# A change to a kernel

A Trainium2 kernel in Tile. Each change is traced through the code before it is run; then its result is given, and at the end why.

## The inputs

From the reference program:

~~~python
D_MODEL = 1024
BATCH = 1
SEQ = 512
DEPTH = 2
GRID_W = 64
CTX_LEN = 256
MLA_HEADS = 8
MLA_NOPE = 64
MLA_ROPE = 32
MLA_V = 64
MLA_QK = MLA_NOPE + MLA_ROPE
MLA_WIDTH = MLA_HEADS * MLA_V
Q_RANK = 256
KV_RANK = 128
SC_WIDTH = 256
SC_K = 3
CF_WIDTH = 256
CF_K = 31
D_MIX = MLA_WIDTH + SC_WIDTH + CF_WIDTH
IN_SPLITS = (Q_RANK, KV_RANK, MLA_ROPE, MLA_WIDTH, SC_WIDTH, SC_WIDTH, SC_WIDTH, SC_WIDTH, 2 * CF_WIDTH, CF_WIDTH)
D_IN = Q_RANK + KV_RANK + MLA_ROPE + MLA_WIDTH + 4 * SC_WIDTH + 3 * CF_WIDTH
ROPE_THETA = 10000.0
Q_BLOCK = 128
EPS = 1e-6
LN_EPS = 1e-5
DEPTH_2 = 1
HEAD_DIM = 64
N_HEADS_DIL = 8
N_HEADS_FOX = 8
D_DIL = N_HEADS_DIL * HEAD_DIM
D_FOX = N_HEADS_FOX * HEAD_DIM
D_MIX_2 = D_DIL + D_FOX
D_IN_2 = 3 * D_DIL + 3 * D_FOX + N_HEADS_FOX
DILATED_BRANCHES = ((128, 1), (512, 4), (2048, 16))
SEG = 128
BLOCK_Q = 128
N_BUCKETS = 32
MAX_DISTANCE = 2048
N_GROUPS = 4
EXPERTS_PER_GROUP = 8
N_EXPERTS = N_GROUPS * EXPERTS_PER_GROUP
D_EXPERT = 256
def setup_inputs(seed=0):
    out = dict(first_inputs(seed))
    for name, value in second_inputs(seed + 1).items():
        if name != "x":
            out[name + "_2"] = value
    return out
def setup_inputs(seed=0):
    import zlib
    import numpy as np
    out = dict(_drawn_inputs(seed))
    spreads = {}
    factors = {'q_norm_w': 8.0,
     'kv_norm_w': 5.466,
     'q_head_norm_w': 8.0,
     'k_head_norm_w': 8.0,
     'cf_conv_b': 3.1,
     'cf_ln_w': 4.962,
     'cf_ln_b': 4.354,
     'cf_pw_b': 3.43,
     'out_norm_dil_2': 4.054,
     'out_norm_fox_2': 3.52,
     'ffn_norm_2': 3.076,
     'b_router_group_2': 8.0,
     'b_router_expert_2': 8.0,
     'final_norm_2': 2.739}
    for name, (base, spread) in spreads.items():
        noise = np.random.default_rng([zlib.crc32(name.encode()), seed]).standard_normal(out[name].shape)
        drawn = base * np.exp(spread * noise) if base else spread * noise
        out[name] = __import__('jax').numpy.asarray(drawn.astype(out[name].dtype))
    for name, factor in factors.items():
        out[name] = (out[name] * factor).astype(out[name].dtype)
    return out
~~~

## The kernel

This version passes the check below. Parts that the changes do not touch are left out, as marked.

~~~python
import math
from contextlib import ExitStack
import numpy as np
import concourse.bass as bass
import concourse.tile as tile
from concourse import mybir
from concourse.masks import make_identity
F32 = mybir.dt.float32
F32R = mybir.dt.float32r
I32 = mybir.dt.int32
U32 = mybir.dt.uint32
AF = mybir.ActivationFunctionType
OP = mybir.AluOpType
AX = mybir.AxisListType
D = 1024
T = 512
TC = 256
N_IN = 2720
N_IN2 = 3080
H = 8
NE = 32
DE = 256
EPS = 1e-6
LN_EPS = 1e-5
SM1 = 96 ** -0.5
UNIT = 1040
EV1 = (1, 0)
EV2 = (1, 0)
EVV = (1, 0)
PTC = 3
PS2 = (3, 2, 2)
FV = (0, 0, 0, 1)
FT = ((0, 2, 1), (2, 3, 3), (3, 4, 3))
HB = 2
def host_constants():
    f = np.float32
    rows = T // 64
    pr = np.repeat(np.arange(rows, dtype=f), 64)
    pc = np.tile(np.arange(64, dtype=f), rows)
    inv = (f(10000.0) ** (-np.arange(8, dtype=f) / f(8))).astype(f)
    ang = np.concatenate([pr[:, None] * inv, pc[:, None] * inv], axis=-1).astype(f)
    cos, sin = np.cos(ang).astype(f), np.sin(ang).astype(f)
    rope = np.stack([np.concatenate([cos, cos], -1), np.concatenate([sin, sin], -1)], 1)
    d = np.arange(1024) - 512
    dist = np.maximum(d, 0)
    d32 = np.maximum(dist, 1).astype(f)
    large = 16 + (np.log(d32 / f(16)) / f(math.log(2048 / 16)) * f(16)).astype(np.int32)
    bucket = np.where(dist < 16, dist, np.minimum(large, 31))
    n = (d <= 128).astype(int) + (d % 4 == 0) + (d % 16 == 0)
    ok = (d >= 0) & (n > 0)
    onehot = np.zeros((33, 1024), f)
    onehot[bucket, np.arange(1024)] = 1.0
    onehot[32] = np.where(ok, np.log(np.maximum(n, 1)), -1e30)
    onehot = onehot[:, ::-1].copy()
    return {"k_rope": rope.reshape(T, 64).astype(f), "k_bucket": onehot}
class Fill:
    def __init__(self, gens):
        self.gens, self.ready, self.debt = list(gens), [], 0.0
    def run(self, cost):
        self.debt += cost
        while self.debt > 0 and (self.gens or self.ready):
            while len(self.ready) < 3 and self.gens:
                g = self.gens.pop(0)
                next(g)
                self.ready.append(g)
            c = next(self.ready[0], None)
            if c is None:
                self.ready.pop(0)
            else:
                self.debt -= c
    def level(self):
        self.debt = min(self.debt, 2.0)
TA, TB, PB, LNS = 3, 2, 4, 0.75
FP = (0.9, 0.9)
FF = (0.3, 0.2, 0.3)
PTB = 3
# ... lines 77 to 88 stand in the diff
HACT = (2, 3)
OORD = (4, 5, 0, 1, 6, 7, 2, 3)
class K:
    def __init__(self, tc, I, out, dbg=None):
        self.tc, self.nc, self.I, self.out, self.dbg = tc, tc.nc, I, out, dbg or {}
        self.es = ExitStack()
        self.nlo = 0
        self.single = False
    def pool(self, name, side=None, space=None, reuse="tile"):
        kw = {}
        if side:
            kw["side"] = side
        if space is not None:
            kw["space"] = space
        if space is not bass.MemoryType.DRAM:
            kw["reuse_waits"] = reuse
        return self.tc.alloc_tile_pool(name=name, bufs=1, **kw)
    def setup(self):
        nc = self.nc
        self.cp = self.pool("const")
        self.wp = self.pool("wpool")
        self.ps = self.pool("psum", space=bass.MemoryType.PSUM)
        self.dr = self.pool("dram", space=bass.MemoryType.DRAM)
        self.sp = self.pool("small")
        cp = self.cp
        self.ident = cp.tile([128, 128], F32, name="ident")
        make_identity(nc, self.ident)
        self.identr = cp.tile([128, 128], F32R, name="identr")
        nc.vector.tensor_copy(self.identr, self.ident)
        self.ones = cp.tile([128, 128], F32, name="ones")
        nc.vector.memset(self.ones, 1.0 / 256)
    def pa(self, name="pa"):
        return self.ps.tile([128, 1024], F32, name=name, tag="A", bufs=2)
    def second_banks(self):
        self.ps.release()
        self.ps = self.pool("psum2", space=bass.MemoryType.PSUM)
        self.single = True
    def pb(self, name="pb"):
        return self.ps.tile([128, 512], F32, name=name, tag="A", bufs=PS2[0]) if self.single else self.pa(name)[:, :512]
    def ph(self, name="ph"):
        if self.single:
            return self.pb(name), self.pb(name)
        p = self.pa(name)
        return p[:, :512], p[:, 512:]
    def pt(self, name="ptr"):
        return self.ps.tile([128, 512], F32, name=name, tag="T", bufs=PS2[1] if self.single else 2)
    def pc(self, name="pc"):
        return self.ps.tile([128, 512], F32, name=name, tag="C", bufs=PS2[2] if self.single else 1)
    def po(self, name="po"):
        return self.ps.tile([128, 512], F32, name=name, tag="O", bufs=1)
    def p1(self, name="p1"):
        self.np1 = getattr(self, "np1", 0) + 1
        return self.po(name) if self.np1 % 2 else self.pc(name)
    def lo_engine(self, w=None):
        nc = self.nc
        self.nlo += 1
        return nc.vector
    def split(self, hi, lo, src, eng=None):
        nc = self.nc
        nc.scalar.activation(hi, src, AF.Copy)
        return (eng or nc.vector).tensor_tensor(lo, src, hi.bitcast(F32), op=OP.subtract)
    def evac(self, out, src, pat):
        self.nev = getattr(self, "nev", 0) + 1
        if pat[self.nev % len(pat)]:
            self.nc.scalar.activation(out, src, AF.Copy)
        else:
            self.nc.vector.tensor_copy(out, src)
    def wraw(self, src, ring=None):
        raw = (ring or self.wp).tile([128, UNIT], F32, name="wraw", tag="raw", bufs=8 if ring else 4)
        r3 = raw[:, :1024].rearrange("p (a b) -> p a b", a=2)
        self.nc.sync.dma_start(r3, src)
        return r3
    def wunit(self, src, shape, q=None, eng=None, pool=None, tag=None, ring=None, later=None):
        nc, wp = self.nc, ring or self.wp
        n = int(np.prod(shape[1:]))
        P = shape[0]
        raw = wp.tile([128, UNIT], F32, name="wraw", tag="raw", bufs=8 if ring else 4)
        if pool is not None:
            hi = pool.tile([128, n], F32R, name="whi", tag=tag + "h", bufs=1)
            lo = pool.tile([128, n], F32R, name="wlo", tag=tag + "l", bufs=1)
# ... lines 169 to 189 left out
    def rsq(self, out, src, scale, eps, pool=None):
# ... lines 191 to 195 left out
        V.tensor_scalar(h, src, -0.5 * scale, -0.5 * eps, op0=OP.mult, op1=OP.add)
# ... lines 197 to 205 left out
    def vectors(self, vp, first):
        nc, I, cp = self.nc, self.I, self.cp
        rows = lambda a: a.rearrange("(j p) -> j p", p=128)
# ... lines 209 to 224 left out
        if first:
            v = load("vec0", [rows(I[n][l]) for n in ("b_mod", "norm_w") for l in range(2)])
# ... lines 227 to 230 left out
        v = [load("vec3", [rows(I[n][0]) for n in ("attn_norm_2", "out_norm_dil_2", "out_norm_fox_2", "ffn_norm_2")])]
        for l in range(2):
            v.append(load(f"vec{l + 1}", [I["cf_conv_w"][l].rearrange("k (i p) -> (k i) p", p=128),
                                          I["sc_conv_w"][l].rearrange("k (i p) -> (k i) p", p=128)] +
                          [rows(I[n][l]) for n in ("cf_conv_b", "cf_ln_w", "cf_ln_b", "cf_pw_b")] +
# ... lines 236 to 248 left out
    def cond(self):
# ... lines 250 to 254 left out
        nc.scalar.activation(th, cc, AF.Tanh, scale=0.5)
# ... lines 256 to 260 left out
    def mod_part(self, l, part, pool, bank, ring=None):
# ... lines 262 to 264 left out
        def piece(s, j):
# ... lines 266 to 277 left out
            if j == 6:
                rows = pool.tile([128, 256], F32, name="mrow", tag="mrow", bufs=2)
                nc.scalar.activation(rows, p[:, :256], AF.Copy)
                p = self.pt("pcol")[:, :256]
                for k in range(2):
                    nc.tensor.transpose(p[:, k * 128:(k + 1) * 128], rows[:, k * 128:(k + 1) * 128], self.ident)
# ... lines 284 to 293 left out
    def mod_gate(self, l, outs):
        nc = self.nc
        for s, o in enumerate(outs):
            for hf in range(2):
# ... lines 298 to 302 left out
                nc.scalar.activation(o[:, hf * 512:(hf + 1) * 512], p, AF.Copy)
# ... lines 304 to 314 left out
    def make_h(self, pool, tiles, hT, col, sc, sh):
        nc = self.nc
        for q in range(2):
# ... lines 318 to 323 left out
            for k in range(4):
                c = q * 4 + k
                if k in HACT:
                    nc.scalar.activation(hf[:, k, :], p[:, k, :], AF.Identity, scale=sc[:, c:c + 1],
# ... lines 328 to 334 left out
            nc.scalar.activation(hi, hf, AF.Copy)
            nc.vector.tensor_tensor(lo, hf, hi.bitcast(F32), op=OP.subtract)
            yield
    def turn_h(self, pair):
        nc = self.nc
        for q in range(2):
# ... lines 341 to 346 left out
            if q:
                nc.scalar.activation(o, p, AF.Copy)
            else:
                nc.vector.tensor_copy(o, p)
    def scale_h(self, pair, hT, col, sc, sh):
        nc = self.nc
        for q in range(2):
# ... lines 354 to 359 left out
            nc.scalar.activation(hi, f, AF.Copy)
# ... lines 361 to 364 left out
    def latents(self, l, hT, wl, ts):
# ... lines 366 to 369 left out
        for a, t in enumerate(ts):
# ... lines 371 to 378 left out
            nc.scalar.activation(L[:, c0:416], p[:, :n], AF.Copy)
            sq = tr.tile([128, 768], F32, name="sq", tag="sq", bufs=2)
            if doq:
                nc.scalar.activation(sq[:, :256], L[:, 0:256], AF.Square, scale=0.5 ** 0.5, accum_out=ss[:, 0, a:a + 1])
# ... lines 383 to 391 left out
    def layer(self, l, hT, wl):
# ... lines 393 to 437 left out
        def gate2(g):
            def evac(p, c, n):
                nc.scalar.activation(g[:, c:c + n], p, AF.Tanh, scale=0.5)
# ... lines 441 to 448 left out
        def cf_a(i):
# ... lines 450 to 454 left out
            def evac(p, c, n):
                nc.scalar.activation(z[:, zo[c] + 15:zo[c] + 15 + n], p, AF.Copy)
            yield from cm(1952 + i * 128, evac, self.p1)
        def cf_g(i):
            z, th = zs[i], tmp("thc")
            def evac(p, c, n):
                nc.scalar.activation(th[:, c:c + n], p, AF.Tanh, scale=0.5)
# ... lines 462 to 480 left out
        def sc_in(i):
# ... lines 482 to 486 left out
            def evac(p, c, n):
                o = 514 if c else 1
                nc.scalar.activation(u[:, o:o + n], p, AF.Copy)
# ... lines 490 to 515 left out
        def norm_conv():
# ... lines 517 to 542 left out
            for i in range(2):
                nc.vector.tensor_tensor(d[i], d[i], prs[:, :NTOK], op=OP.mult)
                th = za[i][:, :NTOK]
                nc.scalar.activation(th, d[i], AF.Tanh, scale=lnh[:, 0, i:i + 1], bias=lnh[:, 1, i:i + 1])
                nc.vector.tensor_scalar(d[i], d[i], lnw[:, i:i + 1], lnb[:, i:i + 1], op0=OP.mult, op1=OP.add)
                nc.vector.scalar_tensor_tensor(d[i], th, 1.0, d[i], op0=OP.add, op1=OP.mult)
            for i in range(2):
                yield
                y = za[i]
                for c, n in ((0, 512), (512, 256)):
# ... lines 553 to 557 left out
                    nc.scalar.activation(y[:, c:c + n], p, AF.Identity, scale=0.25, bias=pwh[:, i:i + 1])
# ... lines 559 to 561 left out
        parts = {}
        parts[0] = self.qkv_cT(0, *lat[0][:2], tr, qnw, kvnw, last)
        for t in range(len(lat), 6, 2):
            self.latents(l, hT, wl, (t, t + 1))
        for t in range(6):
            if t < 5:
                parts[t + 1] = self.qkv_cT(t + 1, *lat[t + 1][:2], tr, qnw, kvnw, last)
            self.qkv_tile(l, t, lat[t][0], lat[t][2], parts[t], tr, qtm, ktm, vtm, tabs, last)
# ... lines 570 to 652 left out
    def rowscale(self, v, n, scale, eps):
        nc, sp = self.nc, self.sp
        rs = sp.tile([128, 8], F32, name="rsf", bufs=1)
        self.rsq(rs[:, :n], v, scale, eps)
# ... lines 657 to 675 left out
    def qkv_tile(self, l, t, L, kss, cT, tr, qtm, ktm, vtm, tabs, last):
# ... lines 677 to 688 left out
        nc.scalar.activation(kt[:, :, 0:64], pkv[:, :, 0:64], AF.Copy)
        nc.scalar.activation(vs, pkv[:, :, 64:128], AF.Copy)
        nc.sync.dma_start(vtm[t].rearrange("p (h n) -> p h n", h=8), vs)
        if doq:
# ... lines 693 to 697 left out
            nc.scalar.activation(qt, pq[:, :768].rearrange("p (h n) -> p h n", h=8), AF.Copy)
# ... lines 699 to 733 left out
    def mla_prep(self, h, ap, qtm, ktm, vtm, qk, last):
# ... lines 735 to 745 left out
        def pieces():
            for nm, raw, t0, t1, jj in todo:
# ... lines 748 to 752 left out
                c = slice(t0 * 128, t1 * 128)
                pp = p[:96, :(t1 - t0) * 128]
                nc.scalar.activation(hi[:, c], pp, AF.Copy, scale=w)
# ... lines 756 to 758 left out
    def mla_scores(self, qkv, g, ap):
# ... lines 760 to 763 left out
        for t in (2 * g, 2 * g + 1):
# ... lines 765 to 769 left out
            S = pS[:, :768 - k0]
            P = ap.tile([128, 768], F32, name="P", tag="P", bufs=PB)[:, :768 - k0]
            nm = sp.tile([128, 1], F32, name="nm", bufs=4)
            nc.vector.tensor_reduce(nm, S, axis=AX.X, op=OP.max, negate=True)
            nc.vector.tensor_scalar(nm, nm, SM1, None, op0=OP.mult)
            l = sp.tile([128, 1], F32, name="ll", bufs=4)
            nc.scalar.activation(P, S, AF.Exp, bias=nm, scale=SM1, accum_out=l)
# ... lines 777 to 780 left out
    def mla_out(self, h, g, qkv, Ps, ap, oa):
# ... lines 782 to 814 left out
        nc.scalar.activation(t, pO[64:128], AF.Copy)
# ... lines 816 to 983 left out
    def values(self, half, ts, hT, vst, z=None):
# ... lines 985 to 991 left out
        parts = ((0, 256), (256, 520)) if half else ((0, 512),)
        for t in ts:
            ps = self.ph("pv2") if half else (self.pb("pv2"),)
            for i, (c0, c1) in enumerate(parts):
# ... lines 996 to 1008 left out
    def second_attention(self, hT):
# ... lines 1010 to 1034 left out
        nc.scalar.activation(e, e, AF.Exp, scale=-1.0)
# ... lines 1036 to 1045 left out
        cs = bp.tile([8, 512], F32, name="cs")
        nc.vector.tensor_scalar(cs, p[:8], -1.0, None, op0=OP.mult)
        cd = self.dr.tile([8, 512], F32, name="cd")
        nc.sync.dma_start(cd, cs)
        qk = [[None, None] for _ in range(8)]
        def proj(g, a):
# ... lines 1052 to 1061 left out
            nc.scalar.activation(hi, p, AF.Copy, scale=s)
# ... lines 1063 to 1083 left out
        def pair(g, o):
# ... lines 1085 to 1089 left out
            nc.scalar.activation(hi, o, AF.Copy, scale=w)
# ... lines 1091 to 1147 left out
    def head_scores(self, g, e, qk, cd):
# ... lines 1149 to 1161 left out
        p2, p3, p1 = (self.pb("pS2") for _ in range(3))
# ... lines 1163 to 1182 left out
    def head_out(self, g, e, Ps, vst, oh):
# ... lines 1184 to 1196 left out
        def pv(j, x):
            r = slice(0, 64) if j in (0, 3) else slice(64, 128)
# ... lines 1199 to 1211 left out
        nc.scalar.activation(o[:, 128:], pO[64:128, 128:], AF.Copy)
        nc.scalar.activation(o[:, :128], pO[0:64, :128], AF.Copy)
        nc.vector.tensor_tensor(o[:, 128:], pO[0:64, 128:], o[:, 128:], op=OP.add)
    def second_out(self):
# ... lines 1216 to 1221 left out
        self.wsl = self.ep.tile([128, 32 + NX], F32, name="wsl")
        self.scat = self.ep.tile([128, 32 + NX], U32, name="scat")
        self.tok = self.ep.tile([128, 32 + NX], U32, name="tok")
        self.exinfo = self.ep.tile([1, 1 + NX], I32, name="exinfo")
        self.order = self.ep.tile([1, NE - AH], I32, name="order")
# ... lines 1227 to 1231 left out
        def tile(t):
# ... lines 1233 to 1256 left out
            nc.scalar.activation(h3, x.rearrange("p (c k) -> p k c", k=8), AF.Copy, scale=rs)
# ... lines 1258 to 1279 left out
        R["before"] = c.tile([128, 128], F32R, name="before")
        V.tensor_scalar(R["before"], jp, 0.0, None, op0=OP.is_gt)
# ... lines 1282 to 1324 left out
        nc.tensor.matmul(pr[:, 0:32], R["before"], both[:, t], start=(t == 0), stop=True)
# ... lines 1326 to 1333 left out
    def tables_of(self, pos, c0, n, c, name):
# ... lines 1335 to 1340 left out
        i = V.tensor_tensor(self.tok[:, c0:c0 + n], pf, ez, op=OP.add)
        V.tensor_copy(self.scat[:, c0:c0 + n], pf)
        return i
    def weights_of(self, w, c0, n):
        self.nc.vector.tensor_scalar(self.wsl[:, c0:c0 + n], w, 0.5, None, op0=OP.mult)
    def route_weights(self, c):
# ... lines 1347 to 1368 left out
        ws = c.tile([128, NE - AH], F32, name="wsort")
        self.take(ws, R["wpos"][:, AH:])
        self.weights_of(ws, AH, NE - AH)
    def route_end(self):
# ... lines 1373 to 1376 left out
        self.wd = [self.ex_wd(self.ws[2][e]) for e in range(WH)]
    def sort_experts(self, c):
        nc, R = self.nc, self.R
        V = nc.vector
        n = NE - AH
        big = lambda name: c.tile([128, 1024], F32, name=name, tag="ys", bufs=4)[:, :n * n].rearrange("p (a b) -> p a b", a=n)
# ... lines 1383 to 1400 left out
        take(o, R["io"][:, AH:NE])
        V.tensor_copy(self.order, o[0:1])
        ps = c.tile([128, n], F32, name="psort")
        take(ps, R["pos"][:, AH:NE])
        self.tables_of(ps, AH, n, c, "s")
    def route_extra(self, c):
# ... lines 1407 to 1409 left out
        cap = c.tile([128, 32], F32, name="cap")
        V.memset(cap[:, :AH], 128.0)
        k = cap[:, AH:]
        V.memset(k, float(TIERS[-1][1]))
        for (lim, x), (_, y) in zip(TIERS, TIERS[1:]):
            f = c.tile([128, NE - AH], F32, name="tier", tag="tier", bufs=2)
# ... lines 1416 to 1418 left out
        V.tensor_tensor(over, R["run"], cap, op=OP.subtract)
# ... lines 1420 to 1440 left out
        V.tensor_tensor(x, oh, cap[:, None, None, :].to_broadcast([128, 4, 2, 32]), op=OP.mult)
# ... lines 1442 to 1477 left out
        for w in (g, u):
            v = w.rearrange("(p k) n -> p k n", k=8)
            for j in range(2):
                if i % 5 == 4:
                    r = self.wp.tile([128, UNIT], F32, name="wraw", tag="raw", bufs=4)[:, :1024]
                    r = r.rearrange("p (k n) -> p k n", k=4)
                else:
                    r = self.eraw("eraw", 4, 256)
                nc.sync.dma_start(r, v[:, 4 * j:4 * j + 4, :])
                gu.append(r)
                yield
    def ex_load(self, i, g, u):
        gu = []
        for _ in self.ex_loads(i, g, u, gu):
            pass
        return gu
    def ex_wd(self, d):
        wd = []
        for k in range(2):
            t = self.wp.tile([128, UNIT], F32R, name="w" + "hl"[k], tag=("whi", "wlo")[k], bufs=4).bitcast(F32)[:, :1024]
            self.nc.sync.dma_start(t, d[k * 128:(k + 1) * 128, :])
            wd.append(t)
        return wd
    def turn8(self, out, x, n=128, early=False):
        nc = self.nc
        if n <= 64:
            p = self.pt("pturn").rearrange("p (k n) -> p k n", k=8)[:, :, :n]
            ps = [p[:, 0:4], p[:, 4:8]]
        else:
            ps = [p.rearrange("p (k n) -> p k n", k=4)[:, :, :n] for p in self.ph("pturn")]
        for k in range(8):
            nc.tensor.transpose(ps[k // 4][:, k % 4, :], x[:n, k * 128:(k + 1) * 128], self.ident[:n, :n])
        nc.scalar.activation(out[:, 0:4], ps[0], AF.Copy)
        if early:
            nc.scalar.activation(out[:, 4:8], ps[1], AF.Copy)
        else:
            nc.vector.tensor_copy(out[:, 4:8], ps[1])
    def ex_x(self, tokcol, xg, mp, n=128, early=False):
        nc = self.nc
        nc.gpsimd.indirect_dma_start(out=xg[:n], out_offset=None, in_=self.h2d[:, :],
                                     in_offset=bass.IndirectOffsetOnAxis(ap=tokcol[:n], axis=0),
                                     bounds_check=511, oob_is_err=False)
        m = 128 if n > 64 else 64
        x = mp.tile([128, 8, 128], F32, name="exT", tag="exT", bufs=2)[:, :, :m]
        self.turn8(x, xg, m, early)
        return x
    def ex_gu(self, gu, x, mp):
        p = self.pc("pgu").rearrange("p (s c n) -> p s c n", s=2, c=2)
        for s in range(2):
            for c in range(2):
                for k in range(8):
                    self.last = self.nc.tensor.matmul(p[:, s, c, :], gu[2 * s + k // 4][:, k % 4, c * 128:(c + 1) * 128],
                                                      x[:, k, :], start=(k == 0), stop=(k == 7))
        return self.ex_act(p, mp)
    def ex_half(self, gu, x, mp):
        p = self.pc("pgu")
        for s in range(2):
            for k in range(8):
                r = slice(k % 2 * 64, k % 2 * 64 + 64)
                self.nc.tensor.matmul(p[r, s * 256:s * 256 + 256], x[:, k, :], gu[2 * s + k // 4][:, k % 4, :],
                                      start=(k < 2), stop=(k > 5))
        g = mp.tile([128, 512], F32, name="eg", tag="eg", bufs=2)
        self.nc.scalar.activation(g, p, AF.Copy)
        return g
    def ex_fold(self, g, mp):
        p = self.pt("pfold")[:, :256].rearrange("p (s c n) -> p s c n", s=2, c=2)
        for s in range(2):
            for c in range(2):
                j = (2 * s + c) * 128
                self.nc.tensor.matmul(p[:, s, c, :], g[:, j:j + 128], self.fold, start=True, stop=True)
        return self.ex_act(p, mp)
    def ex_act(self, p, mp):
        nc = self.nc
        h = mp.tile([128, 2, 128], F32, name="eh", tag="eh", bufs=3)[:, :, :p.shape[3]]
        nc.scalar.activation(h, p[:, 0], AF.Tanh, scale=0.5)
        nc.vector.scalar_tensor_tensor(h, h, 1.0, p[:, 0], op0=OP.add, op1=OP.mult)
        nc.vector.tensor_tensor(h, p[:, 1], h, op=OP.mult)
        return h
    def ex_down(self, wd, h, py):
        for s in range(2):
# ... lines 1558 to 1577 stand in the diff
            self.nc.scalar.activation(hi, p, AF.Copy, scale=w)
            self.nc.vector.scalar_tensor_tensor(lo, p, w, hi.bitcast(F32), op0=OP.mult, op1=OP.subtract)
    def ex_scatter(self, ys, scatcol, n=128):
        return self.nc.gpsimd.indirect_dma_start(out=self.yd[:, :],
                                                 out_offset=bass.IndirectOffsetOnAxis(ap=scatcol[:n], axis=0),
                                                 in_=ys, in_offset=None, bounds_check=1023, oob_is_err=False)
    def ex_select(self, sel, tokcol, b, n, mp):
        f = mp.tile([128, 1], F32, name="tokf", tag="tokf", bufs=2)[:n]
        self.nc.vector.tensor_copy(f, tokcol[:n])
        for t in range(4):
            self.nc.vector.tensor_scalar(sel[b:b + n, t * 128:(t + 1) * 128], self.R["io"][:n], 128.0 * t, f,
                                         op0=OP.add, op1=OP.is_equal)
    def ex_add(self, sel, parts, t):
        for p, c in zip(self.ph("psel"), (slice(0, 512), slice(512, 1024))):
            for k in range(2):
                self.nc.tensor.matmul(p, sel[:, t * 128:(t + 1) * 128], parts[k][:, c], start=(k == 0), stop=(k == 1))
            x = self.xk[:, t, c]
            self.nc.vector.tensor_tensor(x, p, x, op=OP.add)
    def finish(self, add):
        nc = self.nc
        raw = self.eraw
        fs = raw("fs")[:, :8].rearrange("p (a t) -> p a t", a=2)
        os = []
        for t in range(4):
            add(t)
            x = self.xk[:, t, :]
            o = raw("fo")
            nc.scalar.activation(o, x, AF.Square, accum_out=fs[:, 0, t:t + 1])
            if not FV[t]:
                nc.gpsimd.tensor_tensor(o, x, self.fin, op=OP.mult)
            os.append(o)
            for a, b, at in FT:
                if at != t:
                    continue
                self.rsq(fs[:, 1, a:b], fs[:, 0, a:b], 1.0 / D, EPS)
                for u in range(a, b):
                    o, rs = os[u], fs[:, 1, u:u + 1]
                    if FV[u]:
                        nc.vector.scalar_tensor_tensor(o, self.xk[:, u, :], rs, self.fin, op0=OP.mult, op1=OP.mult)
                    else:
                        nc.scalar.activation(o, o, AF.Copy, scale=rs)
                    nc.sync.dma_start(self.out[0, u * 128:(u + 1) * 128, :], o)
    def moe(self):
        nc, I, sp, tc = self.nc, self.I, self.sp, self.tc
        xk = self.xk
        mp = self.pool("moe")
        xgs = [mp.tile([128, 1024], F32, name=f"xg{i}") for i in range(2)]
        for x in xgs:
            nc.gpsimd.memset(x, 0.0)
        ws, sc = self.ws, []
        U, Dn, X, Hs, at = dict(enumerate(self.ahead)), dict(enumerate(self.wd)), {}, {}, {}
        cap = [128 if e < AH else next(c for n, c in TIERS if e - AH < n) for e in range(NE)]
        def w_of(i, e):
            if e < AH:
                return ws[i][e]
            if e not in at:
                at[e] = nc.values_load(self.order[0:1, e - AH:e - AH + 1], engines=[mybir.EngineType.SP], min_val=AH,
                                       max_val=NE - 1)
            return ws[i][bass.ds(at[e], 1)].rearrange("o a b -> (o a) b")
        def load(e):
            if e + WH < NE:
                Dn[e + WH] = self.ex_wd(w_of(2, e + WH))
            if e + AH < NE:
                U[e + AH] = self.ex_load(e + AH, w_of(0, e + AH), w_of(1, e + AH))
        def xin(e):
            if e < NE:
                X[e] = self.ex_x(self.tok[:, e:e + 1], xgs[e % 2], mp, cap[e], e < 2)
        xin(0)
        with tc.issue_after(self.tabled.ins):
            self.sort_experts(mp)
        self.fold = mp.tile([128, 64], F32, name="fold")
        for i in range(2):
            nc.vector.tensor_copy(self.fold[64 * i:64 * i + 64], self.ident[64 * i:64 * i + 64, 64 * i:64 * i + 64])
        G = {}
        def gu(e):
            if cap[e] > 64:
                Hs[e] = self.ex_gu(U[e], X[e], mp)
            else:
                G[e] = self.ex_half(U[e], X[e], mp)
        def fold(e):
            if cap[e] <= 64:
                Hs[e] = self.ex_fold(G[e], mp)
        def scatter(e):
            ys = mp.tile([128, 1024], F32, name="ys", tag="ys", bufs=4)[:cap[e]]
            self.ex_rows(Dn[e], Hs[e], self.wsl[:, e:e + 1], ys, cap[e])
            st = self.ex_scatter(ys, self.scat[:, e:e + 1], cap[e])
# ... lines 1664 to 1683 stand in the diff
                for k in range(2):
                    y = B[t, k] = self.eraw("yb")
                    nc.sync.dma_start(y, self.yd[k * 512 + t * 128:k * 512 + t * 128 + 128, :])
            for k in range(2):
                if t:
                    BE[k](nc).tensor_tensor(xk[:, t - 1, :], xk[:, t - 1, :], B[t - 1, k], op=OP.add)
        gu(0)
        xin(1)
        with tc.issue_after(self.last.ins):
            self.route_weights(mp)
        for e in range(NE):
            load(e)
# ... lines 1696 to 1712 stand in the diff
        self.overflow(mp, xgs[0])
        mp.release()
        self.rp.release()
        self.ep.release()
        self.ring[1].release()
        self.ring[0].release()
        self.xp.release()
    def overflow(self, mp, xg):
        nc, I, tc = self.nc, self.I, self.tc
        n = nc.values_load(self.exinfo[0:1, 0:1], min_val=0, max_val=NX - 1)
        with tc.For_i(0, n, 1) as j:
            e = nc.values_load(self.exinfo[0:1, bass.ds(j + 1, 1)], engines=[mybir.EngineType.SP], min_val=0, max_val=NE - 1)
            cols = mp.tile([128, 1], U32, name="ovc", tag="ovc", bufs=1)
            nc.vector.tensor_copy(cols, self.tok[:, bass.ds(j + 32, 1)])
            wc = mp.tile([128, 1], F32, name="ovw", tag="ovw", bufs=1)
            nc.vector.tensor_copy(wc, self.wsl[:, bass.ds(j + 32, 1)])
            ws = [I[f"w_expert_{m}_2"][0][bass.ds(e, 1)].rearrange("o a b -> (o a) b") for m in ("gate", "up", "down")]
            gu, wd = self.ex_load(0, *ws[:2]), self.ex_wd(ws[2])
            x = self.ex_x(cols, xg, mp)
            sel = mp.tile([128, 512], F32R, name="selx")
            self.ex_select(sel, cols, 0, 128, mp)
            py = self.ph("pye")
            self.ex_down(wd, self.ex_gu(gu, x, mp), py)
            parts = [self.eraw("yp").bitcast(F32R) for _ in range(2)]
            self.ex_parts(py, wc, parts)
            self.finish(lambda t: self.ex_add(sel, parts, t))
    def run(self):
        self.setup()
        hT = self.first_block()
        self.second_attention(hT)
        self.second_out()
        self.moe()
        for q in (self.sp, self.dr, self.ps, self.wp, self.cp):
            q.release()
def _run_b2(self, x1):
    nc = self.nc
    self.setup()
    self.tables()
    cp = self.cp
    self.x2d = x1.rearrange("(t p) d -> t p d", p=128)
    self.xp = self.pool("x2", side="right")
    self.hpool = self.pool("h2", side="right")
    hT = [self.hpool.tile([128, 8, 512], F32R, name=f"hT2{k}") for k in "hl"]
    sp0 = self.pool("start")
    v = self.vectors(sp0, False)
    for o, i in next(v):
        nc.sync.dma_start(o, i)
    next(v, None)
    an = self.an
    xt = [sp0.tile([128, 1024], F32, name=f"x0_{t}") for t in range(4)]
    for t in range(4):
        nc.sync.dma_start(xt[t], self.x2d[t])
    for q in range(2):
        self.norm_x(sp0, xt[2 * q:2 * q + 2])
        for _ in self.make_h(sp0, xt[2 * q:2 * q + 2], hT, q * 256, an, None):
            pass
    sp0.release()
    self.second_start(hT)
    self.second_attention(hT)
    self.second_out()
    xk = self.xk
    if "x2" in self.dbg:
        nc.sync.dma_start(self.dbg["x2"].rearrange("(t p) d -> p t d", p=128), xk)
    self.moe()
    for q in (self.sp, self.dr, self.ps, self.wp, self.cp):
        q.release()
K.run_b2 = _run_b2
def body(tc, I, out):
    K(tc, I, out).run()
_INS = ["x", "c", "ctx", "c_ctx", "norm_w", "w_mod", "b_mod", "w_in", "q_norm_w", "w_uq", "kv_norm_w", "w_ukv",
        "q_head_norm_w", "k_head_norm_w", "sc_conv_w", "cf_conv_w", "cf_conv_b", "cf_ln_w", "cf_ln_b", "cf_pw_w",
        "cf_pw_b", "w_out", "w_in_2", "b_forget_2", "attn_norm_2", "out_norm_dil_2", "out_norm_fox_2", "w_out_2",
        "ffn_norm_2", "w_router_group_2", "b_router_group_2", "w_router_expert_2", "b_router_expert_2",
        "w_expert_gate_2", "w_expert_up_2", "w_expert_down_2", "rel_bias_2", "final_norm_2"]
def extra_inputs():
    return host_constants()
def kernel(**inputs):
    import concourse.bacc as bacc
    from concourse.bass_utils import run_bass_kernel_spmd
    nc = bacc.Bacc("TRN2", target_bir_lowering=False, num_devices=1)
# ... lines 1793 to 1803 left out
~~~

## The check

Each version is built for the chip and then run in the instruction-level simulator with its race detector on. The run must end, and the outputs must be finite and agree with the reference within bounds. A version can fail by a data race, a semaphore race, a deadlock, NaN or inf, wrong values, a read of memory that it has not written, or a refusal by the build. The simulator fills memory that was never written with NaN and refuses most reads of bytes that still belong to an earlier tile. Tile gives a tile its slot at its first write; tiles of one tag take their slots in the order in which the code first writes them, while other ready work may be reordered; a deadlock over slots is found when the kernel is built. The race detector takes semaphore waits and drains, with what follows from them, as order. Queue order serves between TensorE's matmuls and transposes, except in the row-tile case below; on another engine it does not order a compute instruction's write after an earlier compute instruction's read, whatever the distance. It also counts as data races, when nothing orders them, two engines on one PSUM bank and 32-partition quadrant, reads included; two matmuls from different row tiles of one tiling mode into one bank and quadrant; and two Pool instructions in which different Q7 cores both read or both write the same 16 partitions, the cores being counted from each operand's start partition. A wait on an engine's compute instruction covers its earlier compute instructions. Most reads of SBUF or PSUM bytes last written under another tensor's name are refused, padding included.

## Change 1, to the kernel above

~~~diff
--- before.py
+++ after.py
@@ -77,12 +77,12 @@
 FA, FB = 1.2, 2.4
 AH = 5
 WH = 3
-TIERS = ((3, 128), (5, 96), (12, 64), (15, 48), (32, 32))
+TIERS = ((3, 128), (5, 96), (15, 64), (32, 32))
 NX = 16
-SX = 20
+SX = 10
 EL = 3
 SO = ((0, 0, 0, 1, 1, 1, 0, 2, 2, 2, 1, 0), (3, 0, 3, 1, 3, 2, 3, 1, 2, 3, 2, 3))
-RB = 1
+RB = 12
 BE = (lambda nc: nc.vector, lambda nc: nc.vector)
 LWP = 16
 SR = (1.2, 0.9, 0.9)
@@ -1558,20 +1558,19 @@
             for k in range(2):
                 self.nc.tensor.matmul(py[s], h[:, k, :], wd[k][:, s * 512:(s + 1) * 512], start=(k == 0), stop=(k == 1))
     def ex_rows(self, wd, h, w, ys, n):
-        nc = self.nc
         py = self.ph("pye")
         w = w[:n]
         cs = (slice(0, 512), slice(512, 1024))
-        if n > 64:
-            self.ex_down(wd, h, py)
-            nc.scalar.activation(ys[:, cs[0]], py[0][:n], AF.Copy, scale=w)
-            nc.vector.tensor_scalar(ys[:, cs[1]], py[1][:n], w, None, op0=OP.mult)
-            return
-        for p, c in zip(py, cs):
-            for k in range(2):
-                nc.tensor.matmul(p[64 * k:64 * k + 64], h[:, k, :], wd[k][:, c], start=True, stop=True)
-            nc.scalar.activation(ys[:, c], p[64:64 + n], AF.Copy, scale=w)
-            nc.vector.scalar_tensor_tensor(ys[:, c], p[:n], w, ys[:, c], op0=OP.mult, op1=OP.add)
+        self.ex_down(wd, h, py)
+        self.nc.scalar.activation(ys[:, cs[0]], py[0][:n], AF.Copy, scale=w)
+        self.nc.vector.tensor_scalar(ys[:, cs[1]], py[1][:n], w, None, op0=OP.mult)
+    def ex_few(self, wd, h, n):
+        p = self.pb("pyf")
+        py = [p[64 * s:64 * s + n] for s in range(2)]
+        for k in range(2):
+            for s in range(2):
+                self.nc.tensor.matmul(py[s], h[:, k, :n], wd[k][:, s * 512:(s + 1) * 512], start=(k == 0), stop=(k == 1))
+        return py
     def ex_parts(self, py, w, parts):
         for p, c in zip(py, (slice(0, 512), slice(512, 1024))):
             hi, lo = (x[:, c] for x in parts)
@@ -1664,20 +1663,19 @@
             for o in sc:
                 tc.declare_no_dep(st.ins, o.ins, reason="each pair has a row of its own")
             sc.append(st)
-        S = {}
+        S = {"rows": 0}
         def stack(e):
-            j = (e - SX) % 4
-            b = 32 * j
-            if j == 0:
+            n = cap[e]
+            b = S["rows"] % 128
+            S["rows"] += n
+            if b == 0:
                 S["sel"] = mp.tile([128, 512], F32R, name="sel", tag="sel", bufs=2)
                 S["w"] = mp.tile([128, 1], F32, name="w4", tag="w4", bufs=2)
                 S["parts"] = [mp.tile([128, 1024], F32, name="ys", tag="ys", bufs=4).bitcast(F32R) for _ in range(2)]
-            r = slice(b, b + 32)
-            nc.vector.tensor_copy(S["w"][r], self.wsl[0:32, e:e + 1])
-            self.ex_select(S["sel"], self.tok[:, e:e + 1], b, 32, mp)
-            py = [p[r] for p in self.ph("pye")]
-            self.ex_down(Dn[e], Hs[e][:, :, :32], py)
-            self.ex_parts(py, S["w"][r], [p[r] for p in S["parts"]])
+            r = slice(b, b + n)
+            self.ex_select(S["sel"], self.tok[:, e:e + 1], b, n, mp)
+            self.ex_parts(self.ex_few(Dn[e], Hs[e], n), self.wsl[:n, e:e + 1], [p[r] for p in S["parts"]])
+            return b + n == 128
         B = {}
         def back(t):
             if t < 4:
@@ -1696,17 +1694,18 @@
             xin(e + 2)
             if e + 1 < NE:
                 gu(e + 1)
+            full = False
             if e < SX:
                 scatter(e)
             else:
-                stack(e)
+                full = stack(e)
             if e + 1 < NE:
                 fold(e + 1)
             if e == 1:
                 self.route_extra(mp)
-            if SX + RB <= e <= SX + RB + 4:
-                back(e - SX - RB)
-            if e >= SX and (e - SX) % 4 == 3 and e + 1 < NE:
+            if RB <= e <= RB + 4:
+                back(e - RB)
+            if full and e + 1 < NE:
                 for t in range(4):
                     self.ex_add(S["sel"], S["parts"], t)
         self.finish(lambda t: self.ex_add(S["sel"], S["parts"], t))
~~~

### Trace

1. The diff, hunk by hunk.
- Constants: `TIERS` drops its 48-row tier and runs the 64-row tier to index 15. `SX` goes 20 to 10, `RB` 1 to 12.
- `ex_rows`: the `n > 64` branch becomes the only path (two halves of `ph`, tag "A").
- `ex_few` is new: one `pb` bank, halves at partitions 0 and 64.
- `stack`: group position comes from `S["rows"]`. The copy into `S["w"][r]` is removed, and `ex_parts` gets `self.wsl[:n, e:e+1]`. It returns whether the group is full.
- Main loop: `back` runs at e = 12..16, and `ex_add` runs when `full`.

2. Capacities, with `AH = 5`. Experts 0..7 have 128, 8 and 9 have 96, 10..19 have 64, and 20..31 have 32. Does any expert of at most 64 rows still reach `ex_rows`? `scatter` runs for e < 10, so only 128 and 96 reach it. The removed branch has no remaining caller. `route_extra` reads the same `TIERS`, so its printed part follows the change: `V.memset(k, float(TIERS[-1][1]))` gives 32, and the zip has three trips.

3. Group arithmetic. e=10: b=0, rows becomes 64. e=11: b=64, n=64, b+n=128, full. Experts 10..19 give 640 rows, five full groups. e=20: b=640%128=0; e=21: 32; e=22: 64; e=23: 96, full. Experts 20..31 give 384 rows, three groups. e=31 returns true, but `e + 1 < NE` is false, so the last group is added once, by `finish`. No group straddles the 64/32 change. Each of `sel` and `parts` has all 128 rows written before `ex_add` reads it.

4. `ex_few` shapes. `Hs[e]` for cap at most 64 comes from `ex_fold`, whose output is 64 wide, so `h[:, k, :n]` holds for n of 64 and 32. Output is [n, 512] fp32, 2048 bytes, exactly one bank. Is `p[64*s:64*s+n]` a legal column position? Starts are 0 and 64, both allowed by the tile positions.

5. Interleaved accumulation in `ex_few`: (k0,s0 start), (k0,s1 start), (k1,s0), (k1,s1). Does the second start clear the first's bits? The Trainium skill's PSUM page limits the clear to the bank and the quadrants written. s=0 writes quadrants 0 (and 1), s=1 writes 2 (and 3). They are disjoint, so each k=1 matmul adds to its own partial. K is 128 for both, so no distinct row tiles arise.

6. PSUM reads. For n=32 only `p[0:32]` and `p[64:96]` are read, and both were written. In `ex_parts` the vector instruction needs `hi` from the scalar one, so the two are ordered on one half. Any overlap between halves would touch different quadrants.

7. Operands of `ex_parts` as called now, at e=11: `w = self.wsl[:64, 11:12]` starts at SBUF partition 0. `parts` is `p[64:128]`, so `hi` and `lo` start at partition 64. First instruction: `self.nc.scalar.activation(hi, p, AF.Copy, scale=w)`. Input is in PSUM at 0 or 64, scale at 0, output at 64. The old `ex_rows` had `p[64:64+n]` with `scale=w` at 0 and passed, so a scale starting elsewhere than the input is accepted on this engine.

8. Second instruction: `self.nc.vector.scalar_tensor_tensor(lo, p, w, hi.bitcast(F32), op0=OP.mult, op1=OP.subtract)`. The tensor from PSUM is `p`. The SBUF inputs are the pointer scalar `w` at partition 0 and `hi` at partition 64. Do they have to agree? The Trainium skill's VectorE page says the compiler back end compares the start partitions of the SBUF inputs of `scalar_tensor_tensor`, pointer scalar included, and refuses with NCC_IBIR297 when they differ. Its exception is for a pointer scalar in PSUM; `wsl` is `self.ep.tile`, an SBUF tile, so the exception does not apply.

9. Did the old code meet that rule? `nc.vector.tensor_copy(S["w"][r], self.wsl[0:32, e:e + 1])` moved the weight to partitions b..b+32, then `S["w"][r]` and `p[r]` of parts both started at b. The removed `ex_rows` line had `w` and `ys` both at 0, and `overflow` passes `wc` and `parts` at 0. The printed calls to `ex_parts` and `ex_rows` agreed before. After the change e=10 agrees (0,0), while e=11 has (0,64) and e=21, 22, 23 have 32, 64, 96 against 0. The loop is static, so the build meets the instruction whatever the data.

10. `ex_select` at b=64, n=64: inputs `self.R["io"][:n]` and `f` both start at 0, and only the output moves. It is a `tensor_scalar`, which is absent from the checked list, and its inputs agree anyway. `S["w"]` is now allocated and never written or read. No byte is consumed from it, and a slot is given only at a first write.

11. `back` at e=12..16. Scatters end at e=9, so the read of `self.yd` follows all of them in code order and Tile tracks the dependence. Additions into `xk` by `back` and `ex_add` are both on the vector engine with tracked dependences.

12. Ring slots. `yb` tiles fall among the loads of `U[e+5]`, since loads run to e=26. Can a load waiting for a slot held by `yb` block the add that frees it? The add needs only the earlier `yb` DMA and vector work on U[e+1] or older, all issued before. The depth and form of `eraw` are in omitted lines, so this is not fully settled, but no cycle shows in the printed lines.

13. Tag "ys" has 4 slots: two per group, at most two groups live. `sel` has 2. Each is released by `ex_add` before the third group writes. Nothing wrong appears here.

14. Weighing. The arithmetic, the PSUM bits and the slot order hold. The one fault traced is the vector instruction of step 8, whose two SBUF inputs start at partitions 0 and 64 at e=11. It is fixed by the code and met at build time, before any run. What remains uncertain is whether this build applies that verifier check. If it does not, the values themselves look right. The forecast is a refusal by the build.

Verdict before the run: the build refuses it (chance of passing: 21 in 100).

### Result

The version passed the check.

## Why change 1 passed

A near version read memory that it had not written, or went out of bounds:

~~~text
RuntimeError: Attempt to read data for sbuf tensor sel_13882 (id: 1926) accessed memory that's potentially conflicting with
  - sel_13265 (line 1671, 
~~~

From that version to this one:

~~~diff
--- before.py
+++ after.py
@@ -1664,8 +1664,9 @@
                 tc.declare_no_dep(st.ins, o.ins, reason="each pair has a row of its own")
             sc.append(st)
-        S = {}
+        S = {"rows": 0}
         def stack(e):
             n = cap[e]
-            b = (e - SX) % (128 // n) * n
+            b = S["rows"] % 128
+            S["rows"] += n
             if b == 0:
                 S["sel"] = mp.tile([128, 512], F32R, name="sel", tag="sel", bufs=2)
~~~

The easiest place to break was the change from 64-row to 32-row experts inside `stack`. A new `sel` is made only when `b == 0`, and `ex_add` contracts over all 128 rows of it. The code keeps this right with `b = S["rows"] % 128` and `S["rows"] += n`. Experts 10..19 give 640 rows, so e=20 starts at b=0. Experts 20..31 give 384 rows, so e=31 ends at 96+32=128.

The near version used `b = (e - SX) % (128 // n) * n`. At e=20 that is 10 % 4 * 32 = 64, so e=20 and e=21 overwrite rows 64..127 of the `sel` filled by e=18 and e=19, and `ex_add` runs on it again. New tiles then begin at e=22, 26 and 30. The last one gets only rows 0..63, from e=30 and e=31, before `finish` reads all 128.

The message fits this: a read of `sel_13882` touches bytes still belonging to `sel_13265`, likely the earlier holder of that `bufs=2` slot. The rule, that most reads of another tile's bytes are refused, comes from the check and the message.

The vector instruction with the weight at partition 0 and `hi` at 64 was accepted by this build and simulator. A compiled run on a chip is not run.

The trace in hindsight. Step 8 went wrong. It quoted `nc.vector.scalar_tensor_tensor(lo, p, w, hi.bitcast(F32), op0=OP.mult, op1=OP.subtract)`, found the start partitions 0 and 64 correctly, and took the back end's NCC_IBIR297 test, on the page's word alone, as one that this check's build applies. The result shows that it did not refuse. The Trainium skill says the compiler back end refuses such a pair, so page and result stand apart.

The same page offered a counterweight. Its hold model includes an instruction whose pointer scalar and other input start in different quadrants, and says that the next one is held. Its hang condition needs two SBUF tensor inputs, while here `p` is in PSUM and `w` is a scalar. Step 14 named the doubt but still ranked the refusal first.

Step 13 counted only the groups' "ys" tiles, although `scatter` and `sort_experts` share that tag. Step 3 closed the real risk correctly.

To carry over. When stacked pieces of different height share one 128-row tile, run the offset by hand across the change of height and at the last group, checking that each tile starts at 0 and is full before the read. Keep a refusal documented for the compiler back end apart from what the check at hand is known to enforce.
